# A change to a kernel

A Trainium2 kernel in raw Bass for eight cores. Each change is traced through the code before it is run; then its result is given, and at the end why.

## The inputs

From the reference program:

~~~python
D_MODEL = 2048
BATCH = 8
SEQ = 2048
DEPTH = 1
HEAD_DIM = 128
HEADS_PER_GROUP = 8
DILATED_GROUPS = ((128, 1), (512, 4), (2048, 16))
N_GROUPS = len(DILATED_GROUPS)
ATTN_WIDTH = N_GROUPS * HEADS_PER_GROUP * HEAD_DIM
ATTN_OUT_WIDTH = HEADS_PER_GROUP * HEAD_DIM
CONV_WIDTH = D_MODEL
CONV_K = 3
IN_COLS = 3 * ATTN_WIDTH + 3 * CONV_WIDTH + 2 * D_MODEL
FFN_HIDDEN = -(-(8 * D_MODEL) // (3 * 256)) * 256
ALPHA = (2 * DEPTH) ** 0.25
BETA = (8 * DEPTH) ** -0.25
LN_EPS = 1e-5
kernel_name = "hybrid_dilated_attn_shortconv_gated_deepnorm"
def setup_inputs(seed: int = 0) -> dict:
    key = jax.random.key(seed)
    ks = jax.random.split(key, 16)
    f32 = jnp.float32
    d = D_MODEL
    def nrm(k, shape, scale):
        return jax.random.normal(k, shape, f32) * scale
    x = jax.random.normal(ks[0], (BATCH, SEQ, d), f32)
    w_qk = nrm(ks[1], (DEPTH, d, 2 * ATTN_WIDTH), d ** -0.5)
    w_v = nrm(ks[2], (DEPTH, d, ATTN_WIDTH), BETA * d ** -0.5)
    w_conv_in = nrm(ks[3], (DEPTH, d, 3 * CONV_WIDTH), d ** -0.5)
    w_gates = nrm(ks[4], (DEPTH, d, 2 * d), d ** -0.5)
    w_in = jnp.concatenate([w_qk, w_v, w_conv_in, w_gates], axis=-1)
    conv_w = nrm(ks[5], (DEPTH, CONV_K, CONV_WIDTH), CONV_K ** -0.5)
    w_attn_o = nrm(ks[6], (DEPTH, ATTN_OUT_WIDTH, d), BETA * ATTN_OUT_WIDTH ** -0.5)
    w_conv_o = nrm(ks[7], (DEPTH, CONV_WIDTH, d), BETA * CONV_WIDTH ** -0.5)
    w_out = nrm(ks[8], (DEPTH, d, d), BETA * d ** -0.5)
    ln1_g = 1.0 + nrm(ks[9], (DEPTH, d), 0.02)
    ln1_b = nrm(ks[10], (DEPTH, d), 0.02)
    w_ffn_gate = nrm(ks[11], (DEPTH, d, FFN_HIDDEN), d ** -0.5)
    w_ffn_up = nrm(ks[12], (DEPTH, d, FFN_HIDDEN), BETA * d ** -0.5)
    w_ffn_down = nrm(ks[13], (DEPTH, FFN_HIDDEN, d), BETA * FFN_HIDDEN ** -0.5)
    ln2_g = 1.0 + nrm(ks[14], (DEPTH, d), 0.02)
    ln2_b = nrm(ks[15], (DEPTH, d), 0.02)
    return {"x": x, "w_in": w_in, "conv_w": conv_w, "w_attn_o": w_attn_o,
            "w_conv_o": w_conv_o, "w_out": w_out, "ln1_g": ln1_g, "ln1_b": ln1_b,
            "w_ffn_gate": w_ffn_gate, "w_ffn_up": w_ffn_up, "w_ffn_down": w_ffn_down,
            "ln2_g": ln2_g, "ln2_b": ln2_b}
~~~

## The kernel

This version passes the check below. Parts that the changes do not touch are left out, as marked.

~~~python
import numpy as np
from contextlib import ExitStack
import concourse.bass as bass
import concourse.mybir as mybir
from concourse.bass_utils import run_bass_kernel_spmd
F32 = mybir.dt.float32
BF16 = mybir.dt.bfloat16
AF = mybir.ActivationFunctionType
ALU = mybir.AluOpType
D = 2048
S = 2048
NCORES = 8
HD = 128
NHG = 8
# ... lines 15 to 17 left out
NFC = FF // 128
IN_COLS = 3 * AW + 3 * D + 2 * D
ALPHA = 2.0 ** 0.25
EPS = 1e-5
SCALE = HD ** -0.5
KB = 1024
# ... lines 24 to 30 stand in the diff
        self.name = name
        self.writers = {}
        self.readers = {}
class Op:
    __slots__ = ("eng", "fn", "deps", "signal", "idx", "dma_sem", "dma_val", "key")
    def __init__(self, eng, fn):
        self.eng = eng
        self.fn = fn
        self.deps = []
        self.signal = False
        self.idx = None
        self.dma_sem = None
        self.dma_val = None
        self.key = eng
class DmaSem:
    __slots__ = ("sem", "count", "uid")
    _n = 0
    def __init__(self, sem):
        self.sem = sem
        self.count = 0
        DmaSem._n += 1
        self.uid = DmaSem._n
class Sched:
# ... lines 54 to 60 stand in the diff
                deps[id(w)] = (w, True)
        for b in writes:
            for r in b.readers.values():
                if id(r) not in deps:
                    deps[id(r)] = (r, False)
            for w in b.writers.values():
                if id(w) not in deps:
                    deps[id(w)] = (w, False)
        for d, raw in deps.values():
# ... lines 70 to 76 stand in the diff
            op.deps.append(d)
        for b in reads:
# ... lines 79 to 87 stand in the diff
        o = Op(queue, lambda e: e.dma_start(out=out, in_=in_))
        dsem.count += 1
        o.dma_sem = dsem
        o.dma_val = 16 * dsem.count
        o.key = ("dma", dsem.uid)
        self._link(o, reads, writes)
        self.streams[queue].append(o)
        return o
    def emit(self, nc, block, esems, final_waits):
        for e in self.ENGS:
            n = 0
            for o in self.streams[e]:
                if o.dma_sem is None and o.signal:
                    n += 1
                    o.idx = n
        def run(ename, eng):
            waited = {}
            for o in self.streams[ename]:
                for d in o.deps:
                    if d.dma_sem is not None:
                        sem, val, k = d.dma_sem.sem, d.dma_val, ("d", d.dma_sem.uid)
                    else:
                        sem, val, k = esems[d.eng], d.idx, ("e", d.eng)
                    if waited.get(k, 0) >= val:
                        continue
                    waited[k] = val
                    eng.wait_ge(sem, val)
                ins = o.fn(eng)
                if o.dma_sem is not None:
# ... lines 117 to 119 left out
            if ename == "sp":
                for ds in final_waits:
                    eng.wait_ge(ds.sem, 16 * ds.count)
# ... lines 123 to 137 left out
def build_program():
    nc = bass.Bass("TRN2", target_bir_lowering=False, dynamic_dma_scratch_size=4096)
    x_d = nc.dram_tensor("x", [S, D], F32, kind="ExternalInput").ap()
    xt_d = nc.dram_tensor("x_t", [4, 128, 16, 512], F32, kind="ExternalInput").ap()
    w_in = nc.dram_tensor("w_in", [IN_COLS // 128, 128, 2048], F32, kind="ExternalInput").ap()
    conv_w = nc.dram_tensor("conv_w", [128, 16 * 3], F32, kind="ExternalInput").ap()
    w_ao = nc.dram_tensor("w_attn_o", [8, 128, 2048], F32, kind="ExternalInput").ap()
    w_co = nc.dram_tensor("w_conv_o", [16, 128, 2048], F32, kind="ExternalInput").ap()
    w_o = nc.dram_tensor("w_out", [16, 128, 2048], F32, kind="ExternalInput").ap()
    w_g = nc.dram_tensor("w_ffn_gate", [NFC, 128, 2048], F32, kind="ExternalInput").ap()
    w_u = nc.dram_tensor("w_ffn_up", [NFC, 128, 2048], F32, kind="ExternalInput").ap()
    w_d = nc.dram_tensor("w_ffn_down", [NFC, 128, 2048], F32, kind="ExternalInput").ap()
# ... lines 150 to 155 stand in the diff
        return es.enter_context(nc.sbuf_tensor(name, shape, dt))
    def mksem(name):
        return es.enter_context(nc.semaphore(name))
    def dsem(name):
        return DmaSem(mksem(name))
# ... lines 161 to 165 left out
    halo = sb("halo", [128, 32], F32)
    small = sb("small", [128, 8, 32], F32)
    lnT = sb("lnT", [128, 32], F32)
    NSLAB = 9
    slabs = sb("slabs", [128, NSLAB, 2048], BF16)
    NTMP = 7
    tmps = sb("tmps", [128, NTMP, 516], F32)
    arena = sb("arena", [128, 5 * 8192], F32)
    cells = [Buf(f"c{i}") for i in range(160)]
    def vf(off, n):
        return arena[:, off // 4:off // 4 + n]
    def vb(off, n):
        return arena[:, off // 4:off // 4 + n // 2].bitcast(BF16)
    def cl(off, nbytes):
        return cells[off // KB:(off + nbytes - 1) // KB + 1]
    A0, A1, RB, RC, RE = 0, 32 * KB, 64 * KB, 96 * KB, 128 * KB
    banks = [es.enter_context(nc.psum_tensor(f"pb{i}", [128, 512], F32)) for i in range(8)]
    bank_bufs = [Buf(f"bank{i}") for i in range(8)]
    pool_rr = {}
    def next_bank(pool):
        k = pool_rr.get(pool, 0)
        pool_rr[pool] = k + 1
        i = pool[k % len(pool)]
        return banks[i], bank_bufs[i]
    P_ACC = (0, 1, 2, 3)
    P_S = (4, 5)
    P_PROJ = (6, 7)
    P_ALL = (0, 1, 2, 3, 4, 5, 6, 7)
    P_MAIN = (0, 1, 2, 3, 4, 5)
    P_TP = (6, 7)
    gp = {"pool": P_PROJ}
    esems = {e: mksem(f"sem_{e}") for e in Sched.ENGS}
# ... lines 198 to 222 stand in the diff
    def copy_op(eng, out, in_, reads, writes):
        if eng == "act":
# ... lines 225 to 238 stand in the diff
        else:
            sch.op("dve", lambda e: e.tensor_scalar(out=out, in0=in0, scalar1=s1, scalar2=s2, op0=op0, op1=op1), reads, writes)
    def vstt(out, in0, scalar, in1, op0, op1, reads, writes):
        sch.op("dve", lambda e: e.scalar_tensor_tensor(out=out, in0=in0, scalar=scalar, in1=in1, op0=op0, op1=op1),
               reads, writes)
    def vcp(out, in_, reads, writes, eng="dve"):
        sch.op(eng, lambda e: e.tensor_copy(out=out, in_=in_), reads, writes)
    def vrecip(out, in_, reads, writes):
        sch.op("dve", lambda e: e.reciprocal(out=out, in_=in_), reads, writes)
    S_xt = [dsem(f"s_xt{i}") for i in range(16)]
    def load_xt(off, width, s, tt, q):
        o = off + q * 8 * width + s * KB
        dst = vb(off, 16 * width).rearrange("p (a b) -> p a b", a=16)[:, 4 * q:4 * q + 4, s * 512:(s + 1) * 512]
        c_dst = [c for kc in range(4) for c in cl(o + kc * 2 * width, KB)]
        sch.dma("pool", S_xt[4 * tt + q], dst, xt_d[tt][:, 4 * q:4 * q + 4, :], writes=c_dst)
    W0 = {}
    def first_weights(i):
# ... lines 256 to 262 stand in the diff
            load_xt(A0, 2048, tt, tt, q)
    first_weights(1)
    for tt in (2, 3):
        for q in range(4):
            load_xt(A0, 2048, tt, tt, q)
    S_cw = [dsem("s_cw0"), dsem("s_cw1")]
    sch.dma("sp", S_cw[0], cw[:, :], conv_w, writes=[B_const])
# ... lines 270 to 279 left out
        cs = slice(s * 128, (s + 1) * 128)
# ... lines 281 to 288 left out
        off = A0 + kc * 4 * KB + t0 * 2
# ... lines 290 to 300 left out
    def attn_ap(h, t0, n):
        half, o = divmod(t0, 1024)
        off = RE + half * 16 * KB + h * 2 * KB + o * 2
        return vb(off, n), cl(off, n * 2)
    def make_head(i):
# ... lines 306 to 309 left out
        col = g * NHG + h
# ... lines 311 to 317 left out
        def proj_group(nm, dst, c_dst, tt):
            weights()
            sl_ = W0[(i, nm)]
            wv = sl_.rows(16)
            bk, bb = next_bank(P_PROJ)
# ... lines 323 to 328 stand in the diff
            sl_ = W0[(i, "v")]
            wv = sl_.rows(16)
            bk, bb = next_bank(P_PROJ)
            for j in range(4):
# ... lines 333 to 336 left out
                for kc in range(16):
                    if dil == 16:
                        t_, c_ = xtile(kc, 0, 2048)
                        lhs = t_.rearrange("p (l r) -> p r l", r=16)[:, r, :]
                    elif dil == 4:
                        t_, c_ = xtile(kc, n * 512, 512)
                        lhs = t_.rearrange("p (l r) -> p r l", r=4)[:, r, :]
                    else:
# ... lines 345 to 350 stand in the diff
        pk = [lambda tt=tt: proj_group("k", kT, ck, tt) for tt in range(4)]
        pv = [lambda b4=b4: v_group(b4) for b4 in range(4)]
        units = []
        if dil == 16:
            for u in range(4):
                units.append([(b, b) for b in range(4 * u, 4 * u + 4)])
# ... lines 357 to 416 left out
            def st(u=u):
                issue_PV(u)
                if u + LOOK < nu:
                    issue_S(u + LOOK)
            asteps.append(st)
        fins = []
        if g == 2:
            for qd in range(4):
                def fin(qd=qd):
                    cs = slice(512 * qd, 512 * qd + 512)
                    cd, cn = c_den[2 * qd:2 * qd + 2], c_num[2 * qd:2 * qd + 2]
                    vrecip(den[:, cs], den[:, cs], cd, cd)
                    o, co = attn_ap(h, 512 * qd, 512)
                    vtt(o, num[:, cs], den[:, cs], ALU.mult, cn + cd, co)
                fins.append(fin)
# ... lines 432 to 439 stand in the diff
        off = XT[h] + kc * (4, 2)[h] * KB + s * KB
        return vb(off, 512), cl(off, KB)
# ... lines 442 to 518 stand in the diff
        gap = (nch + R - 1) // R
        jobs = [(cb, tb) for cb in range(4) for tb in range(8)]
        loaded = {}
        def wrow(cb, kc):
# ... lines 523 to 530 stand in the diff
            if nxt < len(jobs) and len(live) < R and (not live or live[-1][1] >= gap):
                live.append([jobs[nxt], 0, next_bank(pool)])
                nxt += 1
# ... lines 534 to 547 stand in the diff
    LNP = RE
    lnp = vf(LNP, 4096).rearrange("p (a d) -> p a d", a=2)
    c_lnp = cl(LNP, 16 * KB)
    XN = (RC + 16 * KB, RC + 20 * KB, RC + 24 * KB, RC + 28 * KB)
    def x1v(h, tb):
        return vf(X1[h][tb], 2048), cl(X1[h][tb], 8 * KB)
    def ln_part(h, tb, cb):
        yv, cy = x1v(h, tb)
        sm, Bs = small[:, tb, :], B_small[tb]
# ... lines 557 to 559 left out
        sm, Bs = small[:, tb, :], B_small[tb]
# ... lines 561 to 564 left out
    def ln_finish(h, tb, store):
        yv, cy = x1v(h, tb)
        sm, Bs = small[:, tb, :], B_small[tb]
        act(yv, yv, AF.Identity, cy + [Bs], cy, bias=sm[:, 27:28], scale=sm[:, 26:27])
        vtt(yv, yv, lnp[:, 0, :], ALU.mult, cy + c_lnp, cy)
        vtt(yv, yv, lnp[:, 1, :], ALU.add, cy + c_lnp, cy)
        if store:
            t0 = h * 1024 + tb * 128
            sch.dma("sp", S_out[tb], y_d[t0:t0 + 128, :], yv, reads=cy)
    def load_resid(h):
        for cb in range(4):
            for b4 in range(2):
                off = X1[h][4 * b4]
                dst = vf(off, 8192).rearrange("p (a d) -> p a d", a=4)[:, :, cb * 512:(cb + 1) * 512]
                t0 = h * 1024 + b4 * 512
                src = x_d[t0:t0 + 512, cb * 512:(cb + 1) * 512].rearrange("(a p) d -> p a d", p=128)
# ... lines 581 to 587 stand in the diff
            xn, cx = vb(o, 2048), cl(o, 4 * KB)
            sm, Bs = small[:, tb, :], B_small[tb]
            yv, cy = x1v(h, tb)
            for half in range(2):
                bk, bb = next_bank(P_TP)
                bkb = bk[:, :].bitcast(BF16)
# ... lines 594 to 607 left out
        def done(cb, tb, bk, bb):
            yv, cy = x1v(h, tb)
            cs = slice(cb * 512, (cb + 1) * 512)
            cc = cy[2 * cb:2 * cb + 2]
            vstt(yv[:, cs], yv[:, cs], ALPHA, bk[:, :], ALU.mult, ALU.add, [bb] + cc, cc)
            ln_part(h, tb, cb)
            if cb == 3:
                ln_scalars(tb)
                o = XN[tb % 4]
# ... lines 617 to 623 stand in the diff
                transposes(ready.pop(0)[0])
        def lhs(kc, tb):
            return chunk(MRG[h], kc, tb // 4)[0][:, (tb % 4) * 128:(tb % 4 + 1) * 128]
        def lhs_cells(kc, tb):
# ... lines 628 to 673 stand in the diff
                    ln_part(h, tb, cb)
                    if cb == 3:
                        ln_scalars(tb)
# ... lines 677 to 684 stand in the diff
                        load_xt(XT[1], 1024, s, 2 + s, q)
            def lhs(kc, tb):
# ... lines 687 to 695 stand in the diff
        if i == 0:
            for tt in tts:
# ... lines 698 to 701 left out
                    lst[tt]()
    for tt in (2, 3):
# ... lines 704 to 710 stand in the diff
        if i + 2 < 24:
            P_ = heads[i + 2][0] + heads[i + 2][1] + heads[i + 2][2]
        else:
            P_ = [ucb0.pop(0) for _ in range(12)]
        k = 0
        for si, a_ in enumerate(A_):
            a_()
            if prev_fins:
                prev_fins.pop(0)()
            target = ((si + 1) * len(P_)) // len(A_)
# ... lines 721 to 745 stand in the diff
        sch.emit(nc, block, esems, S_out)
    es.close()
# ... lines 748 to 754 left out
    for k0, k1 in parts:
# ... lines 756 to 763 left out
    lnp = np.stack([np.broadcast_to(g(k)[None, :], (128, D)) for k in ("ln1_g", "ln1_b", "ln2_g", "ln2_b")], axis=0)
    ao = _cols(g("w_attn_o"), 8)
# ... lines 766 to 782 left out
        maps.append(dict(shared, x=np.ascontiguousarray(x[b]), x_t=np.ascontiguousarray(xt)))
# ... lines 784 to 791 left out
~~~

## The check

Each version is built for the chip and then run in the instruction-level simulator with its race detector on. The run must end, and the outputs must be finite and agree with the reference within bounds. A version can fail by a data race, a semaphore race, a deadlock, NaN or inf, wrong values, a read of memory that it has not written, or a refusal by the build. The simulator fills memory that was never written with NaN and refuses most reads of bytes that still belong to an earlier tile.

## Change 1, to the kernel above

~~~diff
--- before.py
+++ after.py
@@ -24,7 +24,7 @@
 JB_Q, JB_K, JB_V = 0, AW // 128, 2 * AW // 128
 JB_U = 3 * AW // 128
 JB_C, JB_B, JB_GA, JB_GC = JB_U + 16, JB_U + 32, JB_U + 48, JB_U + 64
-PARTS = ((0, 15), (15, 30), (30, 44))
+PARTS = ((0, 14), (14, 28), (28, 44))
 class Buf:
     __slots__ = ("name", "writers", "readers")
     def __init__(self, name):
@@ -54,7 +54,7 @@
     ENGS = ("pe", "act", "dve", "pool", "sp")
     def __init__(self):
         self.streams = {e: [] for e in self.ENGS}
-    def _link(self, op, reads, writes):
+    def _link(self, op, reads, writes, strict=False):
         deps = {}
         for b in reads:
             for w in b.writers.values():
@@ -70,7 +70,7 @@
             if d is op:
                 continue
             if d.dma_sem is None and op.dma_sem is None and d.eng == op.eng:
-                if op.eng == "pe" or not raw:
+                if op.eng == "pe" or not (raw or strict):
                     continue
             if d.dma_sem is None:
                 d.signal = True
@@ -79,9 +79,9 @@
             b.readers[op.key] = op
         for b in writes:
             b.writers[op.key] = op
-    def op(self, eng, fn, reads=(), writes=()):
+    def op(self, eng, fn, reads=(), writes=(), strict=False):
         o = Op(eng, fn)
-        self._link(o, reads, writes)
+        self._link(o, reads, writes, strict)
         self.streams[eng].append(o)
         return o
     def dma(self, queue, dsem, out, in_, reads=(), writes=()):
@@ -150,6 +150,7 @@
     ln_d = nc.dram_tensor("ln_params", [4, 128, D], F32, kind="ExternalInput").ap()
     lnT_d = nc.dram_tensor("ln_t", [128, 32], F32, kind="ExternalInput").ap()
     y_d = nc.dram_tensor("y", [S, D], F32, kind="ExternalOutput").ap()
+    at_d = nc.dram_tensor("attn_keep", [128, 8192], BF16, kind="Internal").ap()
     es = ExitStack()
     sch = Sched()
     def sb(name, shape, dt):
@@ -198,25 +199,56 @@
     B_const = Buf("const")
     B_slab = [Buf(f"slab{i}") for i in range(NSLAB)]
     S_slab = [dsem(f"s_slab{i}") for i in range(NSLAB)]
+    B_half = [Buf("half0"), Buf("half1")]
     B_tmp = [Buf(f"tmp{i}") for i in range(NTMP)]
     B_small = [Buf(f"small{i}") for i in range(8)]
     B_halo = Buf("halo")
-    rr = {"slab": 0, "tmp": 0, "evac": 0}
+    rr = {"half": 0, "evac": 0}
+    free_slabs = list(range(NSLAB - 1))
+    slab_of = {}
     class Slab:
-        def __init__(self, src):
-            self.gen = rr["slab"]
-            rr["slab"] += 1
-            self.i = self.gen % NSLAB
+        def __init__(self, src, uses):
+            self.i = free_slabs.pop(0)
+            self.uses = uses
+            slab_of[self.i] = self
             self.buf = B_slab[self.i]
             self.view = slabs[:, self.i, :]
-            sch.dma("pool", S_slab[self.i], self.view, src, writes=[self.buf])
+            if src is not None:
+                sch.dma("pool", S_slab[self.i], self.view, src, writes=[self.buf])
         def rows(self, n):
-            assert rr["slab"] - self.gen <= NSLAB
+            assert slab_of[self.i] is self
             return self.view.rearrange("p (a b) -> p a b", a=n)
-    def tmp():
-        i = rr["tmp"] % NTMP
-        rr["tmp"] += 1
-        return tmps[:, i, :], B_tmp[i]
+        def used(self, n=1):
+            self.uses -= n
+            assert self.uses >= 0 and slab_of[self.i] is self
+            if self.uses == 0:
+                slab_of[self.i] = None
+                free_slabs.append(self.i)
+    wide = list(range(NTMP))
+    narrow = []
+    tiles = {}
+    def tmp(w=False):
+        if not w and narrow:
+            k = narrow.pop(0)
+            v, b = vf(k, 512), cl(k, 2 * KB)
+        else:
+            k = wide.pop(0)
+            v, b = tmps[:, k, :], [B_tmp[k]]
+            k = -1 - k
+        tiles[k] = b
+        return v, b, k
+    def drop(t):
+        k = t[2]
+        del tiles[k]
+        if k < 0:
+            wide.append(-1 - k)
+        else:
+            narrow.append(k)
+    def give_tiles(offs):
+        narrow.extend(offs)
+    def take_tiles(offs):
+        for o in offs:
+            narrow.remove(o)
     def evac_engine():
         rr["evac"] += 1
         return "act" if rr["evac"] % 2 else "dve"
@@ -225,14 +257,14 @@
             sch.op("act", lambda e: e.activation(out=out, in_=in_, func=AF.Copy), reads, writes)
         else:
             sch.op(eng, lambda e: e.tensor_copy(out=out, in_=in_), reads, writes)
-    def mm(out, lhsT, rhs, start, stop, reads, writes):
-        sch.op("pe", lambda e: e.matmul(out, lhsT, rhs, start=start, stop=stop), reads, writes)
+    def mm(out, lhsT, rhs, start, stop, reads, writes, onto=False):
+        sch.op("pe", lambda e: e.matmul(out, lhsT, rhs, start=start, stop=stop, skip_group_check=onto), reads, writes)
     def tp(out, in_, reads, writes):
         sch.op("pe", lambda e: e.transpose(out=out, in_=in_, identity=ident[:, :]), reads, writes)
     def act(out, in_, func, reads, writes, **kw):
         sch.op("act", lambda e: e.activation(out=out, in_=in_, func=func, **kw), reads, writes)
-    def vtt(out, in0, in1, op, reads, writes, eng="dve"):
-        sch.op(eng, lambda e: e.tensor_tensor(out=out, in0=in0, in1=in1, op=op), reads, writes)
+    def vtt(out, in0, in1, op, reads, writes, strict=False):
+        sch.op("dve", lambda e: e.tensor_tensor(out=out, in0=in0, in1=in1, op=op), reads, writes, strict)
     def vts(out, in0, s1, s2, op0, op1, reads, writes):
         if s2 is None:
             sch.op("dve", lambda e: e.tensor_scalar(out=out, in0=in0, scalar1=s1, scalar2=None, op0=op0), reads, writes)
@@ -256,7 +288,7 @@
         h, g = divmod(i, 3)
         col = g * NHG + h
         for nm, jb in (("q", JB_Q), ("k", JB_K), ("v", JB_V)):
-            W0[(i, nm)] = Slab(w_in[jb + col])
+            W0[(i, nm)] = Slab(w_in[jb + col], 4)
     first_weights(0)
     for tt in (0, 1):
         for q in range(4):
@@ -323,6 +355,7 @@
             for kc in range(16):
                 r_, c_ = xtile(kc, tt * 512, 512)
                 mm(bk[:, :], wv[:, kc, :], r_, kc == 0, kc == 15, [sl_.buf] + c_, [bb])
+            sl_.used()
             copy_op(evac_engine(), dst[:, tt * 512:(tt + 1) * 512], bk[:, :], [bb], [c_dst[tt]])
         def v_group(b4):
             weights()
@@ -345,6 +378,7 @@
                         lhs, c_ = xtile(kc, n * 128, 128)
                     mm(bk[:, j * 128:(j + 1) * 128], lhs, wv[:, kc, :], kc == 0, kc == 15,
                        [sl_.buf] + c_, [bb])
+            sl_.used()
             dst = vsb[:, b4::4, :] if dil == 4 else vsb[:, b4 * 4:(b4 + 1) * 4, :]
             copy_op(evac_engine(), dst, bk[:, :].rearrange("p (b d) -> p b d", b=4), [bb], cv)
         pq = [lambda tt=tt: proj_group("q", qT, cq, tt) for tt in range(4)]
@@ -432,8 +466,11 @@
         return pq, pk, pv, asteps, fins
     XT = (A0, RB)
     MRG = (RB, A0)
+    SCR = (RB, A0)
     X1 = ([A0 + 8 * KB * i for i in range(8)],
           [RB + 8 * KB * i for i in range(4)] + [A1 + 8 * KB * i for i in range(4)])
+    NCONV = 4
+    LEAD = 64
     def cws(j, tap):
         return cw[:, j * 3 + tap: j * 3 + tap + 1]
     def xs(h, s, kc):
@@ -442,77 +479,244 @@
     def chunk(base, j, s):
         off = base + j * 2 * KB + s * KB
         return vb(off, 512), cl(off, KB)
+    class Blk:
+        def __init__(self, off, pitch):
+            self.off = off
+            self.pitch = pitch
+        def at(self, kc):
+            o = self.off + kc * self.pitch
+            return vb(o, 512), cl(o, KB)
+        def full(self):
+            o = self.off % self.pitch
+            return vb(self.off - o, 8 * self.pitch // 2).rearrange(
+                "p (a b) -> p a b", a=8)[:, :, o // 2:o // 2 + 512]
+        def cells(self):
+            return [c for k in range(8) for c in cl(self.off + k * self.pitch, KB)]
+    def seven(b11, b12, b21, b22, s1, s6, s7, s4):
+        R = {"B11": b11, "B22": b22, "S1": s1, "S6": s6, "S7": s7, "S4": s4, "S3": b12}
+        def comb(o, x, y, op):
+            return lambda: vtt(o.full(), x.full(), y.full(), op, x.cells() + y.cells(), o.cells(), True)
+        return R, [comb(s7, b21, b22, ALU.add), comb(s1, b11, b22, ALU.add), comb(s6, b11, b12, ALU.add),
+                   comb(s4, b21, b11, ALU.subtract), comb(b12, b12, b22, ALU.subtract)]
+    PRODS = (("M4", "A22", "S4"), ("M5", "s5", "B22"), ("M1", "s1", "S1"), ("M6", "s6", "S6"),
+             ("M2", "s2", "B11"), ("M3", "A11", "S3"), ("M7", "s7", "S7"))
+    def quad_steps(src_a, src_b, R, fin):
+        st = {}
+        def lhs(nm, kc):
+            a, b, c = st["a"], st["b"], st["c"]
+            if nm == "A11":
+                return a.rows(16)[:, kc, :], a.buf
+            if nm == "s5":
+                return a.rows(16)[:, 8 + kc, :], a.buf
+            if nm == "s2":
+                return b.rows(16)[:, kc, :], b.buf
+            if nm == "A22":
+                return b.rows(16)[:, 8 + kc, :], b.buf
+            if nm == "s6":
+                return c.rows(16)[:, kc, :], c.buf
+            if nm == "s7":
+                return c.rows(16)[:, 8 + kc, :], c.buf
+            hh = st["half"]
+            return slabs[:, NSLAB - 1, hh * 1024 + kc * 128:hh * 1024 + (kc + 1) * 128], B_half[hh]
+        def pre0():
+            a, b = st["a"], st["b"] = Slab(src_a, 1), Slab(src_b, 1)
+            c = st["c"] = Slab(None, 1)
+            hh = st["half"] = rr["half"] % 2
+            rr["half"] += 1
+            vtt(c.view, a.view, b.view, ALU.subtract, [a.buf, b.buf], [c.buf])
+        def pre1():
+            a, hh = st["a"], st["half"]
+            vtt(slabs[:, NSLAB - 1, hh * 1024:(hh + 1) * 1024], a.view[:, 0:1024], st["b"].view[:, 1024:2048], ALU.add,
+                [a.buf, st["b"].buf], [B_half[hh]])
+        def pre2():
+            a = st["a"]
+            vtt(a.view[:, 1024:2048], a.view[:, 0:1024], a.view[:, 1024:2048], ALU.add, [a.buf], [a.buf], True)
+        def pre3():
+            b = st["b"]
+            vtt(b.view[:, 0:1024], b.view[:, 0:1024], b.view[:, 1024:2048], ALU.add, [b.buf], [b.buf], True)
+        def prod(nm, l, r):
+            if nm == "M4":
+                for k in "UVXY":
+                    st[k] = next_bank(gp["pool"])
+            bk, bb = st[{"M4": "U", "M2": "U", "M5": "V", "M3": "V", "M1": "X", "M7": "X", "M6": "Y"}[nm]]
+            fresh = nm in ("M4", "M5", "M1", "M6")
+            for kc in range(8):
+                w, bw = lhs(l, kc)
+                r_, c_ = R[r].at(kc)
+                mm(bk[:, :], w, r_, fresh and kc == 0, kc == 7, [bw] + c_, [bb], nm in ("M2", "M3", "M7"))
+            (U, bU), (V, bV) = st["U"], st["V"]
+            if nm == "M4":
+                d = st["d"] = tmp()
+                act(d[0][:, 0:512], U[:, :], AF.Copy, [bU], d[1])
+            elif nm == "M5":
+                d = st["d"]
+                vtt(d[0][:, 0:512], d[0][:, 0:512], V[:, :], ALU.subtract, [bV] + d[1], d[1])
+            elif nm == "M1":
+                e, d = tmp(), st["d"]
+                st["e"] = e
+                vtt(e[0][:, 0:512], bk[:, :], d[0][:, 0:512], ALU.add, [bb] + d[1], e[1])
+            elif nm == "M6":
+                e = st["e"]
+                vtt(e[0][:, 0:512], e[0][:, 0:512], bk[:, :], ALU.subtract, [bb] + e[1], e[1])
+            elif nm == "M2":
+                e = st["e"]
+                vtt(e[0][:, 0:512], e[0][:, 0:512], bk[:, :], ALU.subtract, [bb] + e[1], e[1])
+                fin(1, 0, bk[:, :], [bb], None)
+            elif nm == "M3":
+                e = st["e"]
+                vtt(e[0][:, 0:512], e[0][:, 0:512], bk[:, :], ALU.add, [bb] + e[1], e[1])
+                fin(0, 1, bk[:, :], [bb], None)
+                fin(1, 1, e[0][:, 0:512], e[1], e)
+            elif nm == "M7":
+                d = st["d"]
+                vtt(d[0][:, 0:512], d[0][:, 0:512], bk[:, :], ALU.add, [bb] + d[1], d[1])
+                fin(0, 0, d[0][:, 0:512], d[1], d)
+                for k in "abc":
+                    st[k].used()
+        out = []
+        for n, (nm, l, r) in enumerate(PRODS):
+            out.append((8, lambda nm=nm, l=l, r=r: prod(nm, l, r), [pre0, pre1, pre2, pre3] if n == 0 else None))
+        return out
+    def run_steps(steps, done_pre=0):
+        cum, ev = 0, []
+        for n, (cost, fn, pre) in enumerate(steps):
+            if pre and not (n == 0 and done_pre):
+                ev.append((cum, n, pre))
+            cum += cost
+        cum = 0
+        fire = []
+        for n, (cost, fn, pre) in enumerate(steps):
+            while ev and (ev[0][0] - LEAD <= cum or ev[0][1] <= n):
+                fire += [(ev[0][1], f) for f in ev[0][2]]
+                ev.pop(0)
+            while fire and fire[0][0] <= n:
+                fire.pop(0)[1]()
+            fn()
+            if fire:
+                fire.pop(0)[1]()
+            cum += cost
     def gemm_group(sl_, w, rhs_l):
         bk, bb = next_bank(gp["pool"])
         nk = len(rhs_l)
         for kc, (r, c) in enumerate(rhs_l):
             mm(bk[:, :], w[:, kc, :], r, kc == 0, kc == nk - 1, [sl_.buf] + c, [bb])
+        sl_.used()
         return bk, bb
-    def ucb_steps(h):
+    def evac(func, src, reads, tile, alu_eng=None):
+        t = tile if tile is not None else tmp()
+        act(t[0][:, 0:512], src, func, reads, t[1])
+        return t
+    def ucb_conv_steps(h):
         steps = []
-        for j in range(16):
+        for j in range(NCONV):
             st = {}
             for nm, jb in (("u", JB_U), ("c", JB_C), ("b", JB_B)):
                 for s in range(2):
                     def step(j=j, st=st, nm=nm, jb=jb, s=s):
                         if s == 0:
-                            st["w"] = Slab(w_in[jb + j])
+                            st["w"] = Slab(w_in[jb + j], 2)
                         bk, bb = gemm_group(st["w"], st["w"].rows(16), [xs(h, s, kc) for kc in range(16)])
                         if nm == "u":
-                            us, Bus = st["u", s] = tmp()
-                            act(us[:, 0:512], bk[:, :], AF.Copy, [bb], [Bus])
+                            t = st["u", s] = tmp(True)
+                            act(t[0][:, 0:512], bk[:, :], AF.Copy, [bb], t[1])
                         elif nm == "c":
-                            ya, Bya = st["u", s]
-                            zs, Bzs = tmp()
+                            ya, Bya, _ = st["u", s]
+                            tz = tmp(True)
+                            zs, Bzs, _ = tz
                             hv = halo[:, 2 * j:2 * j + 2]
-                            vcp(zs[:, 0:2], hv, [B_halo], [Bzs])
-                            vtt(zs[:, 2:514], bk[:, :], ya[:, 0:512], ALU.mult, [bb, Bya], [Bzs])
-                            vcp(hv, zs[:, 512:514], [Bzs], [B_halo])
-                            vts(ya[:, 0:512], zs[:, 2:514], cws(j, 0), None, ALU.mult, None, [Bzs, B_const], [Bya])
+                            vcp(zs[:, 0:2], hv, [B_halo], Bzs)
+                            vtt(zs[:, 2:514], bk[:, :], ya[:, 0:512], ALU.mult, [bb] + Bya, Bzs)
+                            vcp(hv, zs[:, 512:514], Bzs, [B_halo])
+                            vts(ya[:, 0:512], zs[:, 2:514], cws(j, 0), None, ALU.mult, None, Bzs + [B_const], Bya)
                             vstt(ya[:, 0:512], zs[:, 1:513], cws(j, 1), ya[:, 0:512], ALU.mult, ALU.add,
-                                 [Bzs, Bya, B_const], [Bya])
+                                 Bzs + Bya + [B_const], Bya)
                             vstt(ya[:, 0:512], zs[:, 0:512], cws(j, 2), ya[:, 0:512], ALU.mult, ALU.add,
-                                 [Bzs, Bya, B_const], [Bya])
+                                 Bzs + Bya + [B_const], Bya)
+                            drop(tz)
                         else:
-                            ya, Bya = st["u", s]
+                            ya, Bya, _ = st["u", s]
                             o, co = chunk(RC, j, s)
-                            vtt(o, bk[:, :], ya[:, 0:512], ALU.mult, [bb, Bya], co)
+                            vtt(o, bk[:, :], ya[:, 0:512], ALU.mult, [bb] + Bya, co)
+                            drop(st["u", s])
                     steps.append(step)
         return steps
-    def gate_steps(h):
+    def mixer_steps(h, R):
         steps = []
-        ao = {}
-        for j in range(16):
-            st = {}
-            for nm in ("ga", "A", "gc", "C"):
-                for s in range(2):
-                    def step(j=j, st=st, nm=nm, s=s):
-                        if nm == "A":
-                            if s == 0 and j % 2 == 0:
-                                ao["w"] = Slab(w_ao[j // 2])
-                            sl_ = ao["w"]
-                            w = sl_.rows(16)[:, 8 * (j % 2):8 * (j % 2) + 8, :]
-                            rhs = [attn_ap(kc, h * 1024 + s * 512, 512) for kc in range(NHG)]
-                        else:
-                            if s == 0:
-                                st["w"] = Slab(w_co[j] if nm == "C" else w_in[(JB_GA if nm == "ga" else JB_GC) + j])
-                            sl_ = st["w"]
-                            w = sl_.rows(16)
-                            rhs = [chunk(RC, kc, s) if nm == "C" else xs(h, s, kc) for kc in range(16)]
-                        bk, bb = gemm_group(sl_, w, rhs)
-                        if nm in ("ga", "gc"):
-                            sg, Bsg = st[nm, s] = tmp()
-                            act(sg[:, 0:512], bk[:, :], AF.Sigmoid, [bb], [Bsg])
-                        elif nm == "A":
-                            sa, Bsa = st["ga", s]
-                            vtt(sa[:, 0:512], bk[:, :], sa[:, 0:512], ALU.mult, [bb, Bsa], [Bsa])
-                        else:
-                            sa, Bsa = st["ga", s]
-                            sc, Bsc = st["gc", s]
-                            vtt(sc[:, 0:512], bk[:, :], sc[:, 0:512], ALU.mult, [bb, Bsc], [Bsc])
-                            o, co = chunk(MRG[h], j, s)
-                            vtt(o, sa[:, 0:512], sc[:, 0:512], ALU.add, [Bsa, Bsc], co)
-                    steps.append(step)
+        Z = (SCR[h], SCR[h] + 5 * KB)
+        Y = (SCR[h] + 10 * KB, SCR[h] + 14 * KB)
+        t_ucb = [SCR[h] + 18 * KB + 2 * KB * i for i in range(7)]
+        t_gate = [RE + (16, 0)[h] * KB + 2 * KB * i for i in range(8)]
+        zv = [vf(o, 1026) for o in Z]
+        cz = [cl(o, 1026 * 4) for o in Z]
+        yv = [vf(o, 1024) for o in Y]
+        cy = [cl(o, 4 * KB) for o in Y]
+        def begin():
+            give_tiles(t_ucb)
+            if h == 0:
+                for x in range(2):
+                    sch.op("dve", lambda e, x=x: e.memset(zv[x][:, 0:2], 0.0), writes=cz[x])
+        steps.append((0, begin, None))
+        for ja in range(NCONV, 16, 2):
+            js = (ja, ja + 1)
+            u, got = {}, {}
+            def fin_u(x, s, v, b, t, u=u):
+                u[x, s] = t if t is not None else evac(AF.Copy, v, b, None)
+            def fin_c(x, s, v, b, t, js=js, u=u, got=got):
+                uv, ub, _ = u[x, s]
+                if h == 1 and s == 0:
+                    vcp(zv[x][:, 0:2], halo[:, 2 * js[x]:2 * js[x] + 2], [B_halo], cz[x])
+                vtt(zv[x][:, 2 + 512 * s:514 + 512 * s], v, uv[:, 0:512], ALU.mult, b + ub, cz[x])
+                drop(u[x, s])
+                if t is not None:
+                    drop(t)
+                got[x] = got.get(x, 0) + 1
+                if got[x] == 2:
+                    j = js[x]
+                    if h == 0:
+                        vcp(halo[:, 2 * j:2 * j + 2], zv[x][:, 1024:1026], cz[x], [B_halo])
+                    act(yv[x], zv[x][:, 2:1026], AF.Identity, cz[x] + [B_const], cy[x], scale=cws(j, 0))
+                    vstt(yv[x], zv[x][:, 1:1025], cws(j, 1), yv[x], ALU.mult, ALU.add, cz[x] + cy[x] + [B_const], cy[x])
+                    vstt(yv[x], zv[x][:, 0:1024], cws(j, 2), yv[x], ALU.mult, ALU.add, cz[x] + cy[x] + [B_const], cy[x])
+            def fin_b(x, s, v, b, t, js=js):
+                o, co = chunk(RC, js[x], s)
+                vtt(o, v, yv[x][:, 512 * s:512 * s + 512], ALU.mult, b + cy[x], co)
+                if t is not None:
+                    drop(t)
+            for jb, fin in ((JB_U, fin_u), (JB_C, fin_c), (JB_B, fin_b)):
+                steps += quad_steps(w_in[jb + ja], w_in[jb + ja + 1], R, fin)
+        def swap():
+            take_tiles(t_ucb)
+            give_tiles(t_gate)
+        steps.append((0, swap, None))
+        for ja in range(0, 16, 2):
+            js = (ja, ja + 1)
+            ga, gc, W = {}, {}, {}
+            def fin_g(x, s, v, b, t, g=ga):
+                g[x, s] = evac(AF.Sigmoid, v, b, t)
+            def step_a(x, s, ja=ja, ga=ga, W=W):
+                if not W:
+                    W["A"] = Slab(w_ao[ja // 2], 4)
+                w = W["A"].rows(16)[:, 8 * x:8 * x + 8, :]
+                bk, bb = gemm_group(W["A"], w, [attn_ap(kc, h * 1024 + s * 512, 512) for kc in range(NHG)])
+                sa, Bsa, _ = ga[x, s]
+                vtt(sa[:, 0:512], bk[:, :], sa[:, 0:512], ALU.mult, [bb] + Bsa, Bsa)
+            def step_c(x, s, js=js, ga=ga, gc=gc, W=W):
+                if s == 0:
+                    W["C", x] = Slab(w_co[js[x]], 2)
+                bk, bb = gemm_group(W["C", x], W["C", x].rows(16), [chunk(RC, kc, s) for kc in range(16)])
+                sa, Bsa, _ = ga[x, s]
+                sc, Bsc, _ = gc[x, s]
+                vtt(sc[:, 0:512], bk[:, :], sc[:, 0:512], ALU.mult, [bb] + Bsc, Bsc)
+                o, co = chunk(MRG[h], js[x], s)
+                vtt(o, sa[:, 0:512], sc[:, 0:512], ALU.add, Bsa + Bsc, co)
+                drop(ga[x, s])
+                drop(gc[x, s])
+            steps += quad_steps(w_in[JB_GA + ja], w_in[JB_GA + ja + 1], R, fin_g)
+            steps += [(8, lambda x=x, s=s, f=step_a: f(x, s), None) for x in range(2) for s in range(2)]
+            steps += quad_steps(w_in[JB_GC + ja], w_in[JB_GC + ja + 1], R,
+                                lambda x, s, v, b, t, gc=gc, f=fin_g: f(x, s, v, b, t, gc))
+            steps += [(16, lambda x=x, s=s, f=step_c: f(x, s), None) for x in range(2) for s in range(2)]
+        steps.append((0, lambda: take_tiles(t_gate), None))
         return steps
     def token_gemm(lhs, lhs_cells, nK, w_src, nslab, done, each_slot=None, R=4, c=2, pool=P_MAIN):
         nch = (nK + c - 1) // c
@@ -523,8 +727,8 @@
             r = cb * nK + kc
             i = r // 4
             if i not in loaded:
-                loaded[i] = Slab(w_src[i])
-            return loaded[i].rows(4)[:, r % 4, :], loaded[i].buf
+                loaded[i] = Slab(w_src[i], 32)
+            return loaded[i].rows(4)[:, r % 4, :], loaded[i]
         live = []
         nxt = 0
         while nxt < len(jobs) or live:
@@ -534,14 +738,15 @@
             for jb in list(live):
                 (cb, tb), k, (bk, bb) = jb
                 for kc in range(k * c, min(nK, k * c + c)):
-                    w, bw = wrow(cb, kc)
-                    mm(bk[:, :], lhs(kc, tb), w, kc == 0, kc == nK - 1, [bw] + lhs_cells(kc, tb), [bb])
+                    w, sl_ = wrow(cb, kc)
+                    mm(bk[:, :], lhs(kc, tb), w, kc == 0, kc == nK - 1, [sl_.buf] + lhs_cells(kc, tb), [bb])
+                    sl_.used()
                 jb[1] += 1
                 if jb[1] == nch:
                     live.remove(jb)
                     done(cb, tb, bk, bb)
             if each_slot is not None:
-                each_slot()
+                each_slot(nxt == len(jobs))
     S_x1 = [dsem(f"s_x1_{i}") for i in range(8)]
     S_out = [dsem(f"s_out_{i}") for i in range(8)]
     S_lnp = dsem("s_lnp")
@@ -581,7 +786,6 @@
                 c_dst = [c for a in range(4) for c in cl(off + a * 8 * KB + cb * 2 * KB, 2 * KB)]
                 sch.dma("sp", S_x1[2 * cb + b4], dst, src, writes=c_dst)
     def out_proj(h):
-        sch.dma("sp", S_lnp, lnp[:, :, :], ln_d[0:2].rearrange("a p d -> p a d"), writes=c_lnp)
         ready = []
         def transposes(tb):
             o = XN[tb % 4]
@@ -617,7 +821,7 @@
                 sm, Bs = small[:, tb, :], B_small[tb]
                 act(vb(o, 2048), yv, AF.Identity, cy + [Bs], cl(o, 4 * KB), bias=sm[:, 27:28], scale=sm[:, 26:27])
                 ready.append([tb, 0])
-        def slot():
+        def slot(last):
             for r in ready:
                 r[1] += 1
             if ready and ready[0][1] >= 5:
@@ -628,46 +832,93 @@
             return chunk(MRG[h], kc, tb // 4)[1]
         token_gemm(lhs, lhs_cells, 16, [w_o[i] for i in range(16)], 16, done, slot)
         return [lambda tb=r[0]: transposes(tb) for r in ready]
+    S_lnq = [dsem("s_lnq0"), dsem("s_lnq1")]
     def ffn(h, left):
-        pend = [lambda tb=tb: ln_finish(h, tb, False) for tb in range(8)]
+        m, e = MRG[h], RE
+        R, combs = seven(Blk(m, 2 * KB), Blk(m + KB, 2 * KB), Blk(m + 16 * KB, 2 * KB), Blk(m + 17 * KB, 2 * KB),
+                         Blk(e, KB), Blk(e + 8 * KB, KB), Blk(e + 16 * KB, KB), Blk(m + 16 * KB, 2 * KB))
+        LNQ = (RE + 24 * KB, RE + 28 * KB)
+        def lnq(cb):
+            o = LNQ[cb % 2]
+            return vf(o, 1024).rearrange("p (a d) -> p a d", a=2), cl(o, 4 * KB)
+        def load_lnq(cb):
+            v, c = lnq(cb)
+            sch.dma("sp", S_lnq[cb % 2], v, ln_d[0:2][:, :, cb * 512:(cb + 1) * 512].rearrange("a p d -> p a d"),
+                    writes=c)
+        load_lnq(0)
+        load_lnq(1)
+        t_p = ([RC + 28 * KB, RC + 30 * KB], [RE + (24 + 2 * i) * KB for i in range(4)])
+        def part_steps(p, k0, k1):
+            steps = []
+            first = k0
+            if p == 0:
+                gp["pool"] = P_MAIN
+                W, sg_of = {}, {}
+                for n, (s, jj, nm) in enumerate([(s, jj, nm) for s in range(2) for jj in (0, 1) for nm in ("g", "u")]):
+                    def step(n=n, s=s, jj=jj, nm=nm):
+                        if s == 0:
+                            W[jj, nm] = Slab((w_g if nm == "g" else w_u)[jj], 2)
+                        bk, bb = gemm_group(W[jj, nm], W[jj, nm].rows(16), [chunk(m, kc, s) for kc in range(16)])
+                        if nm == "g":
+                            sg_of[jj] = evac(AF.Silu, bk[:, :], [bb], None)
+                        else:
+                            sg = sg_of[jj]
+                            o, co = chunk(RC, jj, s)
+                            vtt(o, bk[:, :], sg[0][:, 0:512], ALU.mult, [bb] + sg[1], co)
+                            drop(sg)
+                        if left:
+                            left.pop(0)()
+                            assert n < 4
+                        elif n >= 4:
+                            combs.pop(0)()
+                        if n == 7:
+                            combs.pop(0)()
+                            assert not combs
+                            give_tiles(t_p[0])
+                            gp["pool"] = P_ALL
+                    steps.append((16, step, None))
+                first = 2
+            elif p == 1:
+                steps.append((0, lambda: (take_tiles(t_p[0]), give_tiles(t_p[1])), None))
+            for ja in range(first, k1, 2):
+                sg = {}
+                def fin_g(x, s, v, b, t, sg=sg):
+                    sg[x, s] = evac(AF.Silu, v, b, t)
+                def fin_u(x, s, v, b, t, sg=sg, ja=ja):
+                    o, co = chunk(RC, ja + x - k0, s)
+                    vtt(o, v, sg[x, s][0][:, 0:512], ALU.mult, b + sg[x, s][1], co)
+                    drop(sg[x, s])
+                    if t is not None:
+                        drop(t)
+                steps += quad_steps(w_g[ja], w_g[ja + 1], R, fin_g)
+                steps += quad_steps(w_u[ja], w_u[ja + 1], R, fin_u)
+            return steps
         base = 0
+        steps = part_steps(0, *PARTS[0])
         for p, (k0, k1) in enumerate(PARTS):
             nK = k1 - k0
-            order = []
-            for j in range(k0, k1, 2):
-                js = [jj for jj in (j, j + 1) if jj < k1]
-                if j == 0:
-                    order += [(jj, nm, s) for s in range(2) for jj in js for nm in ("g", "u")]
-                else:
-                    order += [(jj, nm, s) for jj in js for nm in ("g", "u") for s in range(2)]
-            W, sg_of = {}, {}
-            for n, (j, nm, s) in enumerate(order):
-                gp["pool"] = P_MAIN if (p == 0 and n < 12) else P_ALL
-                if (j, nm) not in W:
-                    W[(j, nm)] = Slab((w_g if nm == "g" else w_u)[j])
-                sl_ = W[(j, nm)]
-                bk, bb = gemm_group(sl_, sl_.rows(16), [chunk(MRG[h], kc, s) for kc in range(16)])
-                if nm == "g":
-                    sg, Bsg = sg_of[(j, s)] = tmp()
-                    act(sg[:, 0:512], bk[:, :], AF.Silu, [bb], [Bsg])
-                else:
-                    sg, Bsg = sg_of[(j, s)]
-                    o, co = chunk(RC, j - k0, s)
-                    vtt(o, bk[:, :], sg[:, 0:512], ALU.mult, [bb, Bsg], co)
-                if left:
-                    left.pop(0)()
-                elif n % 4 == 3 and n >= 12 and pend:
-                    pend.pop(0)()
-            while pend:
-                pend.pop(0)()
-            if p == 2:
+            run_steps(steps, p > 0)
+            nxt_pre = []
+            if p < 2:
+                steps = part_steps(p + 1, *PARTS[p + 1])
+                if p == 0:
+                    steps.pop(0)[1]()
+                nxt_pre = list(steps[0][2])
+            else:
+                take_tiles(t_p[1])
                 sch.dma("sp", S_lnp, lnp[:, :, :], ln_d[2:4].rearrange("a p d -> p a d"), writes=c_lnp)
             def done(cb, tb, bk, bb, p=p):
                 yv, cy = x1v(h, tb)
                 cs = slice(cb * 512, (cb + 1) * 512)
                 cc = cy[2 * cb:2 * cb + 2]
                 if p == 0:
+                    sm, Bs = small[:, tb, :], B_small[tb]
+                    lv, lc = lnq(cb)
+                    vstt(yv[:, cs], yv[:, cs], sm[:, 24:25], lv[:, 0, :], ALU.subtract, ALU.mult, cc + lc + [Bs], cc)
+                    vstt(yv[:, cs], yv[:, cs], sm[:, 26:27], lv[:, 1, :], ALU.mult, ALU.add, cc + lc + [Bs], cc)
                     vstt(yv[:, cs], yv[:, cs], ALPHA, bk[:, :], ALU.mult, ALU.add, [bb] + cc, cc)
+                    if tb == 7 and cb < 2:
+                        load_lnq(cb + 2)
                 else:
                     vtt(yv[:, cs], bk[:, :], yv[:, cs], ALU.add, [bb] + cc, cc)
                 if p == 2:
@@ -677,8 +928,10 @@
                         if h == 1:
                             ln_finish(h, tb, True)
             cnt = {"n": 0}
-            def slot(p=p):
+            def slot(last, p=p):
                 cnt["n"] += 1
+                if last and nxt_pre:
+                    nxt_pre.pop(0)()
                 if p == 2 and h == 0 and cnt["n"] in (36, 40, 44, 48):
                     q = (cnt["n"] - 36) // 4
                     for s in range(2):
@@ -687,9 +940,9 @@
                 return chunk(RC, kc, tb // 4)[0][:, (tb % 4) * 128:(tb % 4 + 1) * 128]
             def lhs_cells(kc, tb):
                 return chunk(RC, kc, tb // 4)[1]
-            ns = nK
-            token_gemm(lhs, lhs_cells, nK, [w_d[base + i] for i in range(ns)], ns, done, slot, pool=P_ALL)
-            base += ns
+            token_gemm(lhs, lhs_cells, nK, [w_d[base + i] for i in range(nK)], nK, done, slot, pool=P_ALL)
+            assert not nxt_pre
+            base += nK
     heads = [make_head(i) for i in range(24)]
     for i, tts in ((0, (0, 1)), (1, (0, 1))):
         pq, pk, pv = heads[i][:3]
@@ -704,7 +957,10 @@
         for i in (0, 1):
             pq, pk, pv = heads[i][:3]
             pq[tt](), pk[tt](), pv[tt]()
-    ucb0 = ucb_steps(0)
+    ucb0 = ucb_conv_steps(0)
+    R0, combs0 = seven(Blk(A0, 4 * KB), Blk(A0 + KB, 4 * KB), Blk(A0 + 32 * KB, 4 * KB), Blk(A0 + 33 * KB, 4 * KB),
+                       Blk(A0 + 2 * KB, 4 * KB), Blk(A0 + 3 * KB, 4 * KB),
+                       Blk(A0 + 34 * KB, 4 * KB), Blk(A0 + 35 * KB, 4 * KB))
     prev_fins = []
     for i in range(24):
         A_, F_ = heads[i][3:]
@@ -721,25 +977,36 @@
             while k < target:
                 P_[k]()
                 k += 1
+                if i == 23 and k in (2, 5, 8, 11):
+                    combs0.pop(0)()
         assert not prev_fins
         prev_fins = list(F_)
     for f_ in prev_fins:
         f_()
+    S_keep = [dsem("s_keep0"), dsem("s_keep1")]
+    B_keep = Buf("attn_keep")
+    E1 = RE + 16 * KB
+    sch.dma("sp", S_keep[0], at_d, vb(E1, 8192), reads=cl(E1, 16 * KB), writes=[B_keep])
     gp["pool"] = P_ALL
-    for st in ucb0:
-        st()
-    for st in gate_steps(0):
-        st()
+    assert not ucb0
+    combs0.pop(0)()
+    run_steps(mixer_steps(0, R0))
     load_resid(0)
     ffn(0, out_proj(0))
     gp["pool"] = P_ALL
-    pend2 = [lambda tb=tb: ln_finish(0, tb, True) for tb in range(8)]
-    for n, st in enumerate(ucb_steps(1)):
+    sch.dma("sp", S_keep[1], vb(E1, 8192), at_d, reads=[B_keep], writes=cl(E1, 16 * KB))
+    R1, combs1 = seven(Blk(RB, 2 * KB), Blk(RB + KB, 2 * KB), Blk(RB + 16 * KB, 2 * KB), Blk(RB + 17 * KB, 2 * KB),
+                       Blk(A1, KB), Blk(A1 + 8 * KB, KB), Blk(A1 + 16 * KB, KB), Blk(A1 + 24 * KB, KB))
+    pend2 = [lambda tb=tb: ln_finish(0, tb, True) for tb in (4, 5, 6, 7, 0, 1, 2, 3)]
+    for n, st in enumerate(ucb_conv_steps(1)):
         st()
-        if n % 3 == 2 and pend2:
+        if n % 2 == 1 and pend2:
             pend2.pop(0)()
-    for st in gate_steps(1):
-        st()
+        elif n >= 17 and len(combs1) > 1:
+            combs1.pop(0)()
+    combs1.pop(0)()
+    assert not pend2 and not combs1
+    run_steps(mixer_steps(1, R1))
     load_resid(1)
     ffn(1, out_proj(1))
     with nc.Block() as block:
~~~

### Trace

1. Hunks in order.
- `PARTS`: 14, 14 and 16 chunks.
- `_link`/`op`/`vtt`: a `strict` flag adds same-engine WAR/WAW waits.
- `at_d`: DRAM scratch, semaphores `S_keep`.
- `Slab`: free list of slots 0–7 with use counts; slot 8 becomes `B_half[0..1]`. `tmp`: 7 wide tiles plus lent arena tiles.
- `mm`: passes `skip_group_check`.
- Head slabs: 4 uses each.
- `SCR`, `Blk`, `seven`, `quad_steps`, `run_steps`: a seven-product scheme on banks U, V, X, Y.
- `ucb_conv_steps` (j<4); `mixer_steps` (Z, Y, `t_ucb`, `t_gate`).
- `token_gemm`: slabs of 32 uses, `each_slot(last)`.
- `out_proj`: `lnp` load removed.
- `ffn`: `lnq`/`S_lnq`, LN1 affine moved into `done`, quads.
- Main: `combs0`, `combs1`, save and restore of `E1`.

2. Is the algebra right? `c = a - b` gives s6 = A11−A21 (so Y = −M6) and s7 = A12−A22. `pre0` and `pre1` precede the in-place `pre2` and `pre3`. U = M4+M2 = C21 goes to `fin(1, 0)`; V = M5+M3 = C12 goes to `fin(0, 1)`. d = M4−M5+(M1+M7) = C11. e = M1+M4−M5−Y−U+V = M1−M2+M3+M6 = C22. All four match. In `ffn`, S4 aliases B21, and `comb(s7, b21, b22)` is listed before `comb(s4, b21, b11)`.

3. Accumulating onto a stopped group. M2 runs with `start` false on U, which M4 wrote over all 512 columns. The Trainium skill, "PSUM — Partial Sum Buffer", states that the written bits survive `last_mm` and engine reads until another first matmul covers the bank. U, V, X, Y are four consecutive picks from `P_ALL`, and no `next_bank` call falls between M4 and M7. The sums add. M2 has `bU` in its writes, so it is held behind the ACT copy of M4. The builder's handling of `skip_group_check` is not printed.

4. Does `free_slabs` run empty (8 slots)? A quad costs 56 and `LEAD` is 64.
- Start: quad 1 takes 3, quad 2's `pre0` follows M4, total 6. Quad 3 is queued at cum 48, where `fn()` (M7) frees 3 before `pre0` fires.
- Gates: gc's `pre0` fires 24 into ga (6). The A slab comes after ga's M7 (4). The next ga's `pre0` fires at the first C step (1+3).
- `ffn` p=0: four slabs, step n=4 frees one, then `pre0` brings 6.
- `token_gemm`, nK=14, cb=3: rows 42–55 are slabs 10–13, of which slab 10 is freed in the slot where `last` first holds; 3 plus 3 from `nxt_pre`, total 6. `last` is true for nch=7 slots, enough for four pre-steps.
The peak is 6.

5. Tiles. ucb quads hold 4 `u` tiles plus d and e, 6 of 14. Gates hold 8 of 15. The FFN holds 6 of at least 9. Every tile is dropped before its `take_tiles`. `t_p[0]` at RC+28K lies above part 0's 14 chunks of 2 KB and is withdrawn before part 2 fills 32 KB. `t_p[1]` overlaps `LNQ` but is first drawn in part 1, after part 0's `done` calls, and shares cells with it.

6. Asserts. Heads 22 and 23 pop 12 steps each, 24 = 4·6, so `ucb0` is empty. In `out_proj` (nch 8, gap 2) tb finishes at slot T+2tb and is transposed four slots later, so tb 6 and 7 remain. They go at n=0 and 1; combs go at n=4, 5, 6, 7, 7, five in all. For h=1, `pend2` empties at n=1…15, four combs go at n=17…20 and the fifth after the loop. All hold.

7. Regions. R0's sums overwrite offsets 2–4 KB of each 4 KB row of A0 (tokens 1024–2047) at i=23; the last head projections were issued at i=21, and the cells order the WAR against PE. `t_gate` for h=0 is RE+16K, whose cells the save DMA reads first. The restore reads `B_keep` and writes cells whose FFN readers it is held behind. A1 is `X1[0][4..7]`, stored first by the reordered `pend2`. `halo` for j≥4 is written at h=0 from `zv[x][:, 1024:1026]` and read at h=1 when s==0, before `got[x] == 2` for both x: the order is (1,0), (0,1), (1,1), (0,0). `load_lnq(cb + 2)` has the `lc` cells as writes and follows tb=7's readers, so each `S_lnq` has one DMA in flight: values 16, then 32 in `ffn(0)`, 48, then 64 in `ffn(1)`. The lines that fill `sm[:, 24:25]` are left out.

8. Who reads U after M2? First quad, `JB_U`, ja=4:
`vtt(e[0][:, 0:512], e[0][:, 0:512], bk[:, :], ALU.subtract, [bb] + e[1], e[1])` on DVE, then `fin(1, 0, bk[:, :], [bb], None)`. In `fin_u`, `t` is None, so `evac(AF.Copy, v, b, None)` issues `act(t[0][:, 0:512], src, func, reads, t[1])` on ACT with the whole bank as source.
Is either ordered behind the other? `_link` adds, for reads, only `b.writers`; the writer of `bb` is the last M2 matmul. Readers are consulted only for buffers in `writes`, and neither instruction writes `bb`. The ACT output is a freshly popped tile, not e, so its WAR edges reach only older instructions. The DVE instruction depends on PE and on the earlier DVE write of e. ACT's previous instruction is the M4 copy, long finished, so both engines are released by the same PE semaphore value and read bank U on all 128 partitions together.
The PSUM page of the Trainium skill states that two engines on one bank and quadrant raise `PSUM_COLLISION`, ScalarE read with VectorE read included, and that colliding readers get wrong data. This is an unordered bank conflict.

9. Recurrence. M3 does the same on V with `fin(0, 1, bk[:, :], [bb], None)`. It repeats in every quad whose `fin` is `fin_u` of the mixer or either `fin_g`: 6+16 quads per half in the mixer and 21 in the FFN, two banks each. With `fin_c`, `fin_b` and the FFN's `fin_u` both readers are DVE, one engine. The removed `ucb_steps`, `gate_steps` and FFN loops gave each bank exactly one reading engine, so the pattern is new in the printed lines.

10. Same-engine neighbours without `strict`. `fin_c` writes `zv[x]` on DVE, last read by the DVE `vstt` one pair earlier; many semaphore-gated instructions lie between. `pre0` writes slab c, whose readers are PE and get a wait. The `memset` of `zv[x][:, 0:2]` is followed by a write to columns 2 onward, different bytes. These are possible reports at most, weaker than step 8.

11. Space and operands. SBUF allocations are unchanged; only DRAM grows. Each new `vtt` has at most one PSUM input, all operands start at partition 0, and both `at_d` DMAs are bf16 to bf16 on SP.

12. Weighing. The trace-time asserts, slab and tile counts, algebra and region reuse all close. The ACT and DVE reads of bank U after M2 have no edge on any schedule and come up in the first quad of `mixer_steps(0, R0)`, ahead of any value check. The forecast is a data race reported as a PSUM bank conflict there. A pass remains possible only if the detector lets two readers of one bank through.

Verdict before the run: it fails with a data race (chance of passing: 30 in 100).

### Result

The version failed with a data race.

~~~text
PsumBankConflict: PSUM bank conflict (core 0): DVE READ(pb0) and the earlier Activation READ(pb0) both use PSUM bank 0, partitions 0-31, and nothing orders them: the earlier instruction is Activation instruction #314 and engine DVE is only synchronized with Activation instructions through #313.
Prior Instruction I-29100 : ACT Activation out=[dt.float32@arena_set+22016:[[40960, 128], [1, 512]]] in=[dt.float32@pb0_set:[[512, 128], [1, 512]], 0, 1, 0] func=ActivationFunctionType.Copy  update:S[sem_act]++1
Current Instruction I-32234 : DVE TensorTensor out=[dt.float32@arena_set+21504:[[40960, 128], [1, 512]]] in=[dt.float32@arena_set+21504:[[40960, 128], [1, 512]], dt.float32@pb0_set:[[512, 128], [1, 512]]] op=AluOpType.subtract  update:S[sem_dve]++1
~~~

## Trying a fix

Step 8 found this fault. The earlier Activation READ(pb0), #314, is `evac`'s copy of M2's bank into +22016; the DVE subtract updates e at +21504. DVE is ordered only through #313, likely M4's copy. Naming the bank among `evac`'s writes orders both U and, per step 9, V.

~~~diff
--- before.py
+++ after.py
@@ -605,5 +605,5 @@
     def evac(func, src, reads, tile, alu_eng=None):
         t = tile if tile is not None else tmp()
-        act(t[0][:, 0:512], src, func, reads, t[1])
+        act(t[0][:, 0:512], src, func, reads, t[1] + reads)
         return t
     def ucb_conv_steps(h):
~~~

With the bank in `writes`, `_link` finds the DVE reader of U or V and makes the ACT copy wait for it. The new waits point only to instructions issued earlier, so they close no cycle, and the counts of slabs and tiles stay as they were. The one edit serves the Sigmoid and Silu evacuations as well. What remains is a fault hidden behind this first one: a same-engine reuse without `strict`, or the rounding of the bfloat16 sums in the seven-product scheme. Chance of passing: 72 in 100.

The patched version passed the check.

The pass confirms that the bank in `evac`'s writes orders the reads of U and V and that no second fault trips the simulator; the patched version was not run on a chip. It cures the fault, giving up only the overlap of the two reads. When `evac` gets a tile from a quad, `reads` already equals `t[1]`, so nothing is added. M4's direct `act` still lists its bank in reads alone; M2's matmuls separate it from the next reader.

## Why change 1 failed

The rule comes from the Trainium skill, "PSUM — Partial Sum Buffer": two engines on one bank and quadrant collide, read against read included. `_link` does not order reads against reads; before the change, each printed bank had one reading engine between its matmul groups, and that protected these lines. A chip would be harmed (not run): that page reports status 1004 and wrong data for colliding readers.

The trace in hindsight. The forecast before the run was right, and steps 8 and 9 decided it. Step 9's counts recompute: 6 `JB_U` quads and 16 gate quads per half, 6+7+8 = 21 in the FFN, with U and V in each. The result settles the doubt in step 12: the checker refuses two unordered readers of one bank and quadrant on different engines. The patched version keeps the step 10 accesses and `skip_group_check` unchanged, which settles them for the simulator only. Steps 3 and 7 rested partly on unprinted behaviour or left-out lines (`sm[:, 24:25]`). Step 10 is incomplete on slab c: its slot may earlier have held a or b, which `pre0` to `pre3` also read on DVE. By M4 the PE has waited for `pre3`, the last of these instructions, and `pre0` waits for the slot's PE readers, so that reuse is ordered all the same.

To carry over. When a change gives one quadrant of a PSUM bank a second reader on another engine, check whether an edge orders the two reads; a tracker that links readers only to writers leaves ScalarE and VectorE free to read that quadrant together unless something else orders them.
